# A change to a kernel

A Trainium2 kernel in raw Bass. Each change is traced through the code before it is run; then its result is given, and at the end why.

## The inputs

From the reference program:

~~~python
D_MODEL = 1024
BATCH = 1
SEQ = 512
DEPTH = 1
CTX_LEN = 256
GRID_W = 64
CONV_DIM = D_MODEL
CONV_K = 31
SSM_EXPAND = 2
SSM_INNER = SSM_EXPAND * D_MODEL
SSM_HEAD_DIM = 64
SSM_HEADS = SSM_INNER // SSM_HEAD_DIM
SSM_GROUPS = 8
SSM_HPG = SSM_HEADS // SSM_GROUPS
SSM_STATE = 128
SSM_CONV_K = 5
SSM_CHUNK = 128
SSM_GN = SSM_GROUPS * SSM_STATE
XBC_DIM = SSM_INNER + 2 * SSM_GN
D_FF = 4 * D_MODEL
N_BRANCH = 2
COL_XBC = 0
COL_DT = COL_XBC + XBC_DIM
COL_Z = COL_DT + 2 * SSM_HEADS
COL_GLU = COL_Z + SSM_INNER
COL_GATE = COL_GLU + 2 * CONV_DIM
PROJ_DIM = COL_GATE + N_BRANCH * D_MODEL
EPS = 1e-6
F32 = jnp.float32
_first_inputs = first_inputs
_narrow_inputs = first_inputs
HEAD_DIM = 64
RWKV_HEADS = 8
RWKV_WIDTH = RWKV_HEADS * HEAD_DIM
ATT_Q_HEADS = 8
ATT_KV_HEADS = 2
ATT_GROUP = ATT_Q_HEADS // ATT_KV_HEADS
ATT_WIDTH = ATT_Q_HEADS * HEAD_DIM
KV_WIDTH = ATT_KV_HEADS * HEAD_DIM
WINDOW = 128
BLOCK = 128
DECAY_LORA = 32
ICLR_LORA = 32
GATE_LORA = 96
def setup_inputs(seed=0):
    out = dict(first_inputs(seed))
    for name, value in second_inputs(seed + 1).items():
        if name != "x":
            out[name + "_2"] = value
    for name, value in third_inputs(seed + 2).items():
        if name != "x":
            out[name + "_3"] = value
    return out
def setup_inputs(seed=0):
    import zlib
    import numpy as np
    out = dict(_drawn_inputs(seed))
    spreads = {}
    factors = {'ssm_d': 8.0,
     'gm_ln_g_3': 25.981,
     'gm_ln_b_3': 28.152,
     'gm_b_s_3': 26.518,
     'fox_b_f_3': 48.616,
     'final_norm_g_3': 21.494,
     'ffn_norm_g_3': 3.256,
     'fox_w_o_3': 13.679,
     'ffn_conv_b_3': 3.16,
     'fox_w_qkvf_3': 4.993}
    for name, (base, spread) in spreads.items():
        noise = np.random.default_rng([zlib.crc32(name.encode()), seed]).standard_normal(out[name].shape)
        drawn = base * np.exp(spread * noise) if base else spread * noise
        out[name] = __import__('jax').numpy.asarray(drawn.astype(out[name].dtype))
    for name, factor in factors.items():
        out[name] = (out[name] * factor).astype(out[name].dtype)
    return out
~~~

## The kernel

This version passes the check below. Parts that the changes do not touch are left out, as marked.

~~~python
import math
from contextlib import ExitStack, contextmanager
from itertools import islice
import concourse.bass as bass
from concourse import mybir
F32 = mybir.dt.float32
F32R = mybir.dt.float32r
ALU = mybir.AluOpType
ACT = mybir.ActivationFunctionType
AX = mybir.AxisListType
P = 128
D = 1024
DB = D // P
T = 512
TC = 256
EPS = 1e-6
RING = 4
SLOT = 2048
class Order:
    def __init__(self, eng, sem):
        self.eng, self.sem, self.n = eng, sem, 0
        self.at = None
# ... lines 23 to 32 left out
    def then(self, ins):
        self.wait(self.tick(ins))
    @contextmanager
    def loop(self, iters, per):
        base = self.n
# ... lines 38 to 43 left out
class Stage:
    def __init__(self, nc, name):
        self.nc, self.name, self.ctx, self.sems = nc, name, ExitStack(), []
    def sb(self, name, shape, dtype=F32):
        return self.ctx.enter_context(self.nc.sbuf_tensor(f"{self.name}_{name}", shape, dtype))
    def sb_twice(self, name, shape):
        with self.nc.sbuf_tensor(f"{self.name}_{name}", shape, F32) as whole:
            pass
        return whole, self.sb(f"{name}_low", shape, F32R)
    def banks(self, n):
        return [self.ctx.enter_context(self.nc.psum_tensor(f"{self.name}_bank{k}", [P, 512], F32)) for k in range(n)]
    def sem(self, name):
        self.sems.append(self.nc.alloc_semaphore(f"{self.name}_{name}"))
        return self.sems[-1]
# ... lines 58 to 62 left out
    def __init__(self):
        self.rows, self.first, self.loads = 0, {}, []
    def add(self, name, *pieces):
        n = pieces[0][1].shape[0]
        self.first[name] = self.rows
# ... lines 68 to 81 left out
    pass
# ... lines 83 to 88 stand in the diff
    core.mean_of_head = sb("mean_of_head", [P, P])
    core.eps = sb("eps", [P, 1])
    core.resid = sb("resid", [P, DB, T])
# ... lines 92 to 120 left out
    core.columns = sb("columns", [P, par.tiles * P])
    core.mod = sb("mod", [P, 6 * DB, 2])
    core.cond = sb("cond", [P, DB, 2])
    core.eps2 = sb("eps_squared", [P, 1])[:]
    core.small, core.small_used = sb("small", [P, T]), 0
    core.few = lambda n, rows=P: few_columns(core, n, rows)
    arena = core.arena = Arena(nc, "arena", ARENA)
    core.xs, core.ssm_gate = arena.f(XS_AT, XB), arena.f(SSM_GATE_AT, DB)
    core.tokens_high, core.tokens_low = arena.r(Front.HIGH_AT, DB), arena.r(TOKENS_AT, DB)
    flat = arena.f(FLATS_AT, ATT_AT - FLATS_AT).rearrange("p b t -> p (b t)")
    wide = 3 * RWB * (T + 1)
    core.shifted = flat[:, 0:wide].rearrange("p (b t) -> p b t", b=3 * RWB)
    core.lora = flat[:, wide:wide + 2 * (T + 1)].rearrange("p (b t) -> p b t", b=2)
    left = wide + 2 * (T + 1)
    core.masks = {"joins": flat[:, left:left + (1 + len(LEVELS)) * P].rearrange("p (n t) -> p n t", t=P)}
# ... lines 136 to 138 left out
        core.masks[name] = flat[:, left:left + P]
        left += P
    core.masks["window"] = arena.f(WINDOW_AT, 2).rearrange("p b (c t) -> p (b c) t", t=2 * P)
    core.att = arena.f(ATT_AT, RWB + 2)
    core.att_low, core.att_high = arena.r(SECOND_AT + RWB, RWB), arena.r(SECOND_AT + 5 * RWB, RWB)
    core.r7 = {n: arena.f(SECOND_AT + k * RWB, RWB) for k, n in enumerate(("lw", "en", "bonus", "g", "eg", "a", "kk", "kn"))}
# ... lines 145 to 149 left out
def column(core, name, k=0, n=1):
    first = core.par.first[name]
# ... lines 152 to 154 left out
SSM_GROUPS, SSM_HPG, SSM_P, SSM_N = 8, 4, 64, 128
SSM_HEADS = SSM_GROUPS * SSM_HPG
SSM_INNER = SSM_HEADS * SSM_P
XB = SSM_INNER // P
BB = SSM_GROUPS
CH = T // P
CCH = TC // P
COL_DT = SSM_INNER + 2 * SSM_GROUPS * SSM_N
COL_Z = COL_DT + 2 * SSM_HEADS
COL_GLU = COL_Z + SSM_INNER
COL_GATE = COL_GLU + 2 * D
CONV_K, SHORT_K = 31, 5
SEG = 64
# ... lines 168 to 174 stand in the diff
        arena = core.arena
        self.small, self.used = arena.f(self.SMALL_AT, self.SMALL_BLOCKS).rearrange("p b t -> p (b t)"), 0
        self.upto, self.since = self.columns(P), self.columns(P)
        prelude = arena.f(self.PRELUDE_AT, 1)[:, 0, :]
        self.ones, self.after, self.before = (prelude[:, n * P:(n + 1) * P] for n in range(3))
        H2 = 2 * SSM_HEADS
        small = lambda chunks: self.columns(chunks * H2).rearrange("p (c h) -> p c h", c=chunks)
        self.dt_tm, self.cum, self.grow, self.to_end, self.over, self.to_end_c = (small(n) for n in (CH + CCH, CH, CH, CH, CH, CCH))
        steps = arena.f(self.MIX_AT, 3)
        self.cum_t = steps[0:SSM_HEADS, 0:2, :]
        self.dta_tm = steps[:, 2, 0:(CH + CCH) * H2].rearrange("p (c h) -> p c h", h=H2)
# ... lines 186 to 196 left out
        for src, bank in ((dt, banks[0]), (dta, banks[1])):
# ... lines 198 to 200 left out
    def sum_steps(self, pe, banks):
        H = SSM_HEADS
        pe.wait_ge(self.pre_taken, 2)
        pe.wait_ge(self.made, 4)
        cum, rest, whole, context = self.parts(banks)
# ... lines 206 to 221 left out
    def sum_rows(self, pe, banks):
        H = SSM_HEADS
# ... lines 224 to 242 left out
    def decays(self, act, banks):
        cum, rest, whole, context = self.parts(banks)
        act.wait_ge(self.pre_taken, 3)
        for out, src in ((self.to_end, rest), (self.over, whole), (self.to_end_c, context)):
            act.activation(out, src, ACT.Exp).then_inc(self.pre_exp, 1)
        act.activation(self.grow, self.cum, ACT.Exp).then_inc(self.pre_exp, 1)
    def store_rows(self, act, cum_dram):
        act.wait_ge(self.pre_taken, 5)
        act.dma_start(cum_dram, self.cum_t).then_inc(self.cum_out, 16)
    def build(self, pool, order):
        for m in (self.ones, self.upto, self.since, self.after, self.before):
            mark = order.tick(pool.memset(m, 1.0))
# ... lines 255 to 261 stand in the diff
    W = R * SSM_P
# ... lines 263 to 266 left out
    d_all, skip = masks.columns(H), masks.columns(XB)
    dt_tm, cum, grow, to_end, over, to_end_c = masks.dt_tm, masks.cum, masks.grow, masks.to_end, masks.over, masks.to_end_c
    cum_rows, b_g, c_g = arena.f(M.ROWS_AT, 2 * R), arena.f(M.B_AT, 1)[:, 0, :], arena.f(M.C_AT, 1)[:, 0, :]
    x_tm, b_tm, xc_tm = per_chunk(M.X_TM_AT, 2, W), per_chunk(M.B_TM_AT, 1, P), per_chunk(M.XC_TM_AT, 1, W)
    xc_g = per_chunk(M.XC_AT, 1, TC)
    bc_g, bc_tm = arena.f(M.BC_AT, 1)[:, 0, 0:TC], arena.f(M.BC_AT, 1)[:, 0, TC:2 * TC].rearrange("p (c t) -> p c t", t=P)
    xdt, xend = [per_chunk(M.XDT_AT + 2 * d, 2, W) for d in range(2)], [per_chunk(M.XEND_AT + 2 * d, 2, W) for d in range(2)]
    xcend, cbm = [per_chunk(M.XCEND_AT + d, 1, W) for d in range(2)], [per_chunk(M.CBM_AT + d, 1, P) for d in range(2)]
    mix = arena.f(M.MIX_AT, 2 * R).rearrange("p k (c t) -> p k c t", c=CH)
# ... lines 276 to 279 left out
    high, low = core.tokens_high, core.tokens_low
    banks = st.banks(8)
    turn, cb_bank, side_banks, context_bank = banks[0:2], banks[2], banks[3:5], banks[5]
    token_banks = (*turn, context_bank, banks[6], banks[7])
    step_banks, off_banks = (banks[6], banks[7], cb_bank), (context_bank, banks[6], banks[7], cb_bank)
    lat = lambda k: (high[:, k, :], low[:, k, :])
    job = lambda first: Work(w_in[:, first:first + P], [lat], (DB,), P, by="act")
# ... lines 287 to 293 stand in the diff
    segs, exps, mixes, state_done, states, outer = (sem(n) for n in ("segments", "decays", "mixes", "state_products", "states", "outer_states"))
    diag_done, off_done, ys, y_turned, y_used, z_silu, outs = (sem(n) for n in (
        "diagonal_products", "off_products", "y_sums", "y_turned", "y_used", "z_silu", "group_out"))
    b_in, c_in, xc_in, bc_in = (sem(f"{what}_in") for what in ("b_group", "c_group", "x_context", "b_context"))
    v_order = sem("vector_order")
    by_head = lambda ap: ap.rearrange("p c (r x) -> p c r x", r=R)
    GATE_EARLY, GATE_LATE = 3, 6
    def heads(buf, c0, c1, d, g):
        return buf[:, c0:c1, g * R + d * H:g * R + d * H + R].unsqueeze(3).to_broadcast([P, c1 - c0, R, SSM_P])
    with nc.Block() as block:
        @block.sync
        def _(sp):
            def load_b_and_context(g):
                sp.dma_start(b_g, bc_dram[:, g, :]).then_inc(b_in, 16)
                sp.dma_start(xc_g, cxb_dram[:, g * GB:(g + 1) * GB, :]).then_inc(xc_in, 16)
                sp.dma_start(bc_g, cxb_dram[:, XB + g, :]).then_inc(bc_in, 16)
            def load_c(g):
                sp.dma_start(c_g, bc_dram[:, BB + g, :]).then_inc(c_in, 16)
# ... lines 312 to 323 stand in the diff
                load_b_and_context(g)
                for k in range(2 * R):
# ... lines 326 to 328 left out
                    load_row(g, k)
                flow.load(sp, jobs[3 * g + 2:3 * g + 3])
# ... lines 331 to 336 stand in the diff
                for n, src in enumerate(pieces):
                    ins = pe.transpose(token_banks[k][:, n * P:(n + 1) * P], src, core.ident[:])
                ins.then_inc(turned, 1)
# ... lines 340 to 349 left out
            for g in range(G):
# ... lines 351 to 363 stand in the diff
                    for c in range(CCH):
                        ins = pe.matmul(context_bank[:, d * W:(d + 1) * W], bc_tm[:, c, :], xcend[d][:, c, :], start=c == 0, stop=c == CCH - 1)
                ins.then_inc(state_done, 1)
                flow.multiply(pe, z_jobs[g][1])
                pe.wait_ge(weighted, 4 * g + 4)
                for j in range(CH - 1):
                    for d in range(2):
                        c = j if d == 0 else CH - 1 - j
                        ins = pe.matmul(step_banks[j][:, d * W:(d + 1) * W], b_tm[:, c, :], xend[d][:, c, :], start=True, stop=True)
                    ins.then_inc(state_done, 1)
                pe.wait_ge(mixes, 8 * g + 8)
                for c in range(CH):
                    for d in range(2):
                        for r in range(R):
                            b, half = divmod(r, 2)
                            rows = slice(half * SSM_P, (half + 1) * SSM_P)
# ... lines 380 to 389 left out
                for c in range(CH):
                    pe.wait_ge(ys, 4 * g + c + 1)
                    for b in range(GB):
# ... lines 393 to 398 stand in the diff
                flow.wait_product(act, gate_jobs[g], 0)
                act.activation(ssm_gate[:, g, :], flow.bank(gate_jobs[g], 0), ACT.Sigmoid).then_inc(flow.emptied["act"], 1)
# ... lines 401 to 408 stand in the diff
            def segment(g, k):
                d, r = divmod(k, R)
                h = g * R + d * H + r
                act.wait_ge(rows_in[k], 16 * (g + 1))
                for c in range(CH):
                    ins = act.activation(seg[:, k, c, :], seg[:, k, c, :], ACT.Relu, scale=-1.0, bias=cum[:, c, h:h + 1])
                ins.then_inc(segs, 1)
                act.wait_ge(segs, 8 * g + k + 1)
                act.activation(seg[:, k, :, :], seg[:, k, :, :], ACT.Exp, scale=-1.0).then_inc(exps, 1)
# ... lines 418 to 422 left out
            def outer_states(g):
                act.wait_ge(state_done, 4 * g + 1)
                act.activation(state[0][:, 0, :], context_bank[:, 0:W], ACT.Copy).then_inc(outer, 1)
                act.activation(state[1][:, CH - 1, :], context_bank[:, W:2 * W], ACT.Copy).then_inc(outer, 1)
# ... lines 427 to 443 stand in the diff
                    outer_states(0)
                for k in range(2 * R):
                    if g + 1 < G:
# ... lines 447 to 484 stand in the diff
                    dve.tensor_tensor(mix[:, k, :, :], seg[:, k, :, :], cbm[k // R], ALU.mult).then_inc(mixes, 1)
                flow.split_low(dve, 3 * g + 2)
                dve.wait_ge(context_weighted, 2 * g + 2)
                dve.wait_ge(outer, 2 * g + 2)
                for j in range(CH - 1):
# ... lines 490 to 498 left out
                    dve.sem_inc(states, 1)
                for c in range(CH):
# ... lines 501 to 503 left out
                    factor = grow[:, c, :].rearrange("p (d h) -> p d h", d=2)[:, :, g * R:(g + 1) * R]
                    order.then(dve.tensor_tensor(by_head(off), off_banks[c][:, :].rearrange("p (d r x) -> p d r x", d=2, r=R),
# ... lines 506 to 511 stand in the diff
                    mark = order.tick(dve.scalar_tensor_tensor(x_b, x_b, skip[:, g * GB + b:g * GB + b + 1], turn[b][:, :], ALU.mult, ALU.add))
                order.wait(mark)
# ... lines 514 to 525 stand in the diff
RW = 512
# ... lines 527 to 537 left out
FIRST_JOIN = 1 + len(LEVELS)
# ... lines 539 to 542 left out
    rows = lambda half: slice(64 * half, 64 * half + 64)
# ... lines 544 to 551 left out
    order.then(pool.affine_select(out=window[:, :, P:2 * P], in_=window[:, :, P:2 * P], compare_op=ALU.is_ge, fill=NEG,
                                  base=0, pattern=[[0, CH], [-1, P]], channel_multiplier=1))
    order.then(pool.affine_select(out=full, in_=full, compare_op=ALU.is_ge, fill=0.0, base=0, pattern=[[1, P]], channel_multiplier=-1))
    order.then(pool.tensor_copy(same[0], core.ident[:]))
    order.then(pool.memset(upto, 0.0))
    for half in range(2):
# ... lines 558 to 561 left out
        now, before = same[(n + 1) % 2], same[n % 2]
        order.then(pool.memset(now, 1.0))
        grid = now.rearrange("p (b t) -> p b t", t=m)
        order.then(pool.affine_select(out=grid, in_=grid, compare_op=ALU.is_ge, fill=0.0, base=0, pattern=[[-m, P // m], [0, m]], channel_multiplier=1))
        order.then(pool.affine_select(out=grid, in_=grid, compare_op=ALU.is_ge, fill=0.0, base=m - 1, pattern=[[m, P // m], [0, m]], channel_multiplier=-1))
# ... lines 567 to 571 left out
    by_block, ident = masks["by_block"], core.ident
# ... lines 573 to 575 left out
    nc, ins = core.nc, core.ins
    st = Stage(nc, "branch")
    r7, masks = core.r7, core.masks
    y, y_att = r7["lw"], r7["en"]
    NH2 = NH // 2
    shifted, att, arena = core.shifted, core.att, core.arena
    flat = lambda ap: ap.rearrange("p b t -> p (b t)")
# ... lines 583 to 586 left out
    joins, upper, upto, ident = by_block[:, 0:FIRST_JOIN, :], FIRST_JOIN + 1, FIRST_JOIN + 2, masks["by_block"][:, 0, HEAD:P]
# ... lines 588 to 596 left out
    b_tm, k_tm, v_tm = (arena.f(place + 7 + n, 1)[:, 0, :] for n in range(3))
# ... lines 598 to 603 left out
    banks = st.banks(8)
# ... lines 605 to 607 left out
    sem = st.sem
# ... lines 609 to 611 left out
    turned, token_major = sem("factors_turned"), sem("factors_token_major")
# ... lines 613 to 620 left out
    rows = lambda par: slice(64 * par, 64 * par + 64)
# ... lines 622 to 937 left out
FIRST_AT, RING_AT, WORK_AT, SECOND_AT, EXTRA_AT, NORMED_AT, ARENA = 0, 32, 44, 50, 72, 82, 98
XS_AT, TOKENS_AT, SSM_GATE_AT = 0, 16, 24
FLATS_AT, ATT_AT, WINDOW_AT, LORA_AT = 0, 17, 23, 25
class Arena:
    def __init__(self, nc, name, blocks):
        self.nc, self.name, self.blocks, self.pieces = nc, name, blocks, 0
    def piece(self, first, n, dtype):
        assert first + n <= self.blocks
        self.pieces += 1
        with ExitStack() as ctx:
# ... lines 948 to 954 stand in the diff
        return self.piece(first, n, F32R)
class Work:
    def __init__(self, w, rhs, cuts, cols, by, m=P, ready=None, tokens=False, plain=False, widths=None, ready_at=0):
        self.plain, self.widths, self.ready_at = plain, widths or (T,) * len(rhs), ready_at
        self.w, self.rhs, self.cuts, self.cols, self.by, self.m, self.ready, self.tokens = w, rhs, cuts, cols, by, m, ready, tokens
        self.parts, self.units = len(cuts), len(rhs)
        self.steps = w.shape[1] // cols * self.parts
        self.first_row = [sum(cuts[:n]) for n in range(self.parts)]
        assert sum(cuts) * P == w.shape[0] and max(cuts) * cols <= STEP_COLS and (tokens or cols <= P)
    def blocks(self, s):
        return s // self.parts * self.units
# ... lines 966 to 973 stand in the diff
        self.high = [flat(arena.r(first + per * (RING + n), per)) for n in range(self.AHEAD)]
        self.landed = [st.sem(f"weights_landed{s}") for s in range(RING)]
        self.products, self.high_done, self.low_done = st.sem("products_done"), st.sem("weights_high"), st.sem("weights_low")
# ... lines 977 to 982 stand in the diff
            j.step0, j.done0, j.bank0, j.opens, j.unit_done = len(self.steps), done[j.by], served, [], {}
            for s in range(j.steps):
# ... lines 985 to 988 left out
                for u in range(j.units):
# ... lines 990 to 995 left out
                    if s % j.parts == j.parts - 1:
                        done[j.by] += 1
                        held[(served + j.blocks(s) + u) % len(banks)] = (j.by, done[j.by])
# ... lines 999 to 1004 stand in the diff
    def load(self, sp, jobs, first=0, end=None):
# ... lines 1006 to 1034 stand in the diff
    def multiply(self, pe, j, after=None, ks=None):
        for s in range(j.steps):
            g = j.step0 + s
            q = self.splits_before[g]
# ... lines 1039 to 1045 stand in the diff
                    by, count = j.opens[n]
                    pe.wait_ge(self.emptied[by], count)
                out = self.bank(j, n)
                for k in ks or range(kb):
# ... lines 1050 to 1052 left out
                    first, last = part == 0 and k == 0, part == j.parts - 1 and k == kb - 1
# ... lines 1054 to 1064 left out
    def wait_emptied(self, eng, j, n):
        eng.wait_ge(self.emptied[j.by], j.done0 + n + 1)
class Region:
    def __init__(self, core, name, banks):
        self.core, self.arena, self.st = core, core.arena, Stage(core.nc, name)
        self.banks = self.st.banks(8)
        self.flow_banks = self.banks[0:banks]
        self.acc, self.rms, self.factor, self.scaled = (core.arena.f(WORK_AT + n, 1)[:, 0, :] for n in (0, 3, 4, 5))
        self.squares = [core.arena.f(WORK_AT + n, 1)[:, 0, :] for n in (1, 2)]
        self.normed, self.normed_second = core.arena.f(NORMED_AT, DB), core.arena.f(NORMED_AT + DB, DB)
        self.high, self.low = core.arena.r(NORMED_AT, DB), core.arena.r(NORMED_AT + DB, DB)
        self.few = core.few
# ... lines 1077 to 1090 stand in the diff
    def __init__(self, core, x, ctx_in, u_dram, bc_dram, cxb_dram, masks):
        self.masks = masks
        self.core, self.x, self.ctx_in, self.u_dram, self.bc_dram, self.cxb_dram = core, x, ctx_in, u_dram, bc_dram, cxb_dram
        nc, arena, ins = core.nc, core.arena, core.ins
        st = self.st = Stage(nc, "front")
        sem = st.sem
        flat = lambda ap: ap.rearrange("p b t -> p (b t)")
# ... lines 1098 to 1100 left out
        self.raw = flat(arena.f(self.RAW_AT, 2))[:, 0:core.par.tiles * P].rearrange("p (n t) -> p n t", t=P)
# ... lines 1102 to 1104 left out
        self.high, self.low = core.tokens_high, core.tokens_low
# ... lines 1106 to 1108 left out
        self.bc, self.cxb = arena.f(self.BC_AT, 4), of_context(arena.f(self.CXB_AT, 4))
# ... lines 1110 to 1116 left out
        self.banks = st.banks(8)
        self.ada_banks, self.mod_banks = self.banks[5:7], (self.banks[7], self.banks[4])
# ... lines 1119 to 1127 left out
        self.turned, self.taken, self.chosen = sem("turned"), sem("turned_taken"), sem("chooser_ready")
# ... lines 1129 to 1142 left out
        w_in, w_ada = ins["w_in"][0], ins["w_ada"][0]
# ... lines 1144 to 1168 left out
        self.flow = Flow(st, arena, self.RING_AT, self.banks[0:4], [j for kind, n, j in units])
    def padded_u(self, b):
        return self.halves[b // 4][:, b % 4, :, :]
    def sync(self, sp):
        flow = self.flow
# ... lines 1174 to 1187 left out
        flow.load(sp, [j for kind, n, j in self.units[2:4]])
        sp.dma_start(self.tokens[:, 4:6, :], self.ctx_in.rearrange("(b p) d -> p b d", p=P)).then_inc(self.context_in, 16)
        load_params(self.late_params, self.late_params_in)
        last = [kind for kind, n, j in self.units].index("c") + 4
        flow.load(sp, [j for kind, n, j in self.units[4:last]])
        for b in range(DB):
            if b in self.POOL_B:
                sp.wait_ge(self.pool_conv, (self.POOL_B.index(b) + 1) * (CONV_K - 1))
            else:
# ... lines 1197 to 1202 stand in the diff
        pool.memset(self.raw, 0.0).then_inc(self.zeroed, 1)
        pool.memset(core.ident[:], 0.0).then_inc(self.zeroed, 1)
# ... lines 1205 to 1209 left out
        for half in range(2):
            rows = slice(64 * half, 64 * half + 64)
# ... lines 1212 to 1217 left out
        for half in self.halves:
            pool.memset(half, 0.0).then_inc(self.padded, 1)
        order = Order(pool, self.pool_conv)
# ... lines 1221 to 1228 left out
    def tensor(self, pe):
        core, flow, units = self.core, self.flow, self.units
# ... lines 1231 to 1266 left out
        flow.multiply(pe, units[0][2], ks=range(0, 4))
# ... lines 1268 to 1271 left out
        flow.multiply(pe, units[1][2], ks=range(0, 4))
# ... lines 1273 to 1281 left out
        for at, (kind, i, j) in enumerate(units):
# ... lines 1283 to 1302 left out
            if (kind, i) in self.context_of:
# ... lines 1304 to 1309 left out
                for b in range(CCH):
# ... lines 1311 to 1316 stand in the diff
        if i >= 2:
# ... lines 1318 to 1324 left out
    def modulation(self, pe, i, j):
        flow = self.flow
        if i >= 2:
# ... lines 1328 to 1335 stand in the diff
        if i != self.FIRST_ADA:
# ... lines 1337 to 1357 left out
        core, flow, units, par = self.core, self.flow, self.units, self.core.par
        order = Order(act, self.a_order)
# ... lines 1360 to 1478 left out
        core = self.core
# ... lines 1480 to 1501 left out
        core, flow, order = self.core, self.flow, Order(act, self.dt_parts)
# ... lines 1503 to 1507 left out
        order.n = 0
# ... lines 1509 to 1672 left out
def front_blocks(core, x, ctx_in, scratch, dt, dta, masks):
    front = Front(core, x, ctx_in, scratch["long_conv"], scratch["bc"], scratch["context"], masks)
    front.dt, front.dta, front.cum_dram = dt, dta, scratch["cum"]
    with core.nc.Block() as block:
        @block.sync
        def _(sp):
            front.sync(sp)
        @block.gpsimd
        def _(pool):
            front.pool(pool)
        @block.tensor
        def _(pe):
            front.tensor(pe)
        @block.scalar
        def _(act):
            front.scalar(act)
        @block.vector
# ... lines 1690 to 1695 stand in the diff
        self.acc, *self.squares, self.first = (core.arena.f(EXTRA_AT + n, 1)[:, 0, :] for n in range(4))
class Handoff:
    def __init__(self, rg, name, weight, from_done, whole=False, before=None):
        self.rg, self.core, self.weight, self.from_done, self.whole, self.before = rg, rg.core, weight, from_done, whole, before
        sem = lambda what: rg.st.sem(f"{name}_{what}")
        self.high_done, self.low_done, self.squared, self.added = sem("high"), sem("low"), sem("squared"), sem("added")
        self.summed, self.rooted, self.ready = sem("summed"), sem("rooted"), sem("factor")
        self.per = 2 if before else 1
        self.sums = self.per * (DB - 1) + (1 if before else 0)
# ... lines 1705 to 1761 left out
    def __init__(self, rg, name, w_gate, w_up, w_down):
        self.rg, sem = rg, lambda what: rg.st.sem(f"{name}_{what}")
        arena = rg.arena
        self.whole, self.low, self.high = arena.f(FIRST_AT, F2B), arena.r(FIRST_AT, F2B), arena.r(SECOND_AT, F2B)
        self.silu_done, self.high_done, self.low_done, self.resid_done = sem("silu"), sem("hidden_high"), sem("hidden_low"), sem("resid")
        self.order = sem("vector_order")
        self.gate = Work(w_gate, [self.operand], (DB,), P, by="dve", ready=self.wait_operand)
        self.up = Work(w_up, [self.operand], (DB,), P, by="dve")
        self.down = Work(w_down, [lambda k: (self.high[:, k, :], self.low[:, k, :])], (8, 7, 7), P, by="dve",
                        ready=lambda pe, k: pe.wait_ge(self.low_done, k + 1))
        self.jobs = [self.gate, self.up, self.down]
# ... lines 1773 to 2187 left out
    def load(self, sp):
        flow, cum_k = self.flow, self.cum_k
        flow.load(sp, [self.fj, self.qj])
        sp.wait_ge(self.cum_ready, 1)
        sp.dma_start(self.cum_dram, self.cum).then_inc(self.cum_out, 16)
        flow.load(sp, [self.kj])
        sp.wait_ge(self.cum_out, 16)
        sp.dma_start(cum_k.rearrange("p h t -> p (h t)"),
                     self.cum_dram.rearrange("(o h) t -> o (h t)", o=1).to_broadcast([P, FH * T])).then_inc(self.spread, 16)
        flow.load(sp, [self.vj, self.outj])
# ... lines 2198 to 2392 left out
    def __init__(self, rg, result):
        self.rg, self.result = rg, result
        sem = lambda what: rg.st.sem(f"finish_{what}")
        self.out = rg.arena.f(FIRST_AT, 2 * CH).rearrange("p (c h) t -> p c h t", c=CH)
        self.turned, self.taken, self.sent = sem("turned"), [sem("taken_by_scalar"), sem("taken_by_vector")], sem("sent")
# ... lines 2398 to 2461 left out
    def load(self, sp):
        self.flow.load(sp, [self.gatej], 0, RING)
        sp.dma_start(self.u, self.u_dram).then_inc(self.u_in, 16)
        self.flow.load(sp, [self.gatej], RING)
        self.flow.load(sp, self.jobs[1:])
# ... lines 2467 to 2704 left out
    def load(self, sp):
        flow, ins = self.flow, self.rg.core.ins
        flow.load(sp, [self.wa, self.xg])
        a = slice(LORA_W, LORA_W + LORA_A)
        for place, name in ((self.up[0:LORA_W, 0, :], "rwkv_w_lora_up_2"), (self.up[a, 0, :], "rwkv_a_lora_up_2"), (self.up[0:LORA_G, 1, :], "rwkv_g_lora_up_2")):
            sp.dma_start(place, ins[name][0]).then_inc(self.lora_in, 16)
        flow.load(sp, [self.rkv, self.attj, self.gate])
# ... lines 2712 to 2911 left out
class Join:
# ... lines 2913 to 2934 left out
    def load(self, sp):
        self.flow.load(sp, [self.attj], 0, RING)
        for half in (1, 0):
            sp.dma_start(self.gates[:, half * DB:(half + 1) * DB, :], self.gates_dram[:, half * DB:(half + 1) * DB, :]).then_inc(self.gates_in[half], 16)
        self.flow.load(sp, [self.attj], RING)
        self.flow.load(sp, self.jobs[1:])
# ... lines 2941 to 2987 left out
    def vector(self, dve):
# ... lines 2989 to 3016 left out
        for n in range(rwkvj.steps):
# ... lines 3018 to 3021 left out
            dve.tensor_tensor(gates[:, n, :], gates[:, n, :], gates[:, DB + n, :], ALU.add).then_inc(self.added, 1)
            dve.wait_ge(self.rounded, n + 1)
            dve.tensor_tensor(self.merged_low[:, n, :], gates[:, n, :], self.merged_high[:, n, :].bitcast(F32), ALU.subtract).then_inc(self.ready, 1)
        for n in range(outj.steps):
            flow.wait_product(dve, outj, n)
            dve.tensor_tensor(resid[:, n, :], flow.bank(outj, n), resid[:, n, :], ALU.add).then_inc(flow.emptied["dve"], 1)
            flow.wait_emptied(dve, outj, n)
# ... lines 3029 to 3041 stand in the diff
                        before=NormBefore(core, lambda k: column(core, "final_norm_w", k)))
    to_mix = Handoff(rg, "into_mix", lambda k: column(core, "mix_norm_2", k), swiglu.resid_done)
# ... lines 3044 to 3147 left out
def build(nc, ins, result):
    dram = lambda name, shape: nc.dram_tensor(name, shape, F32).ap()
    scratch = {"long_conv": dram("scratch_long_conv", [P, DB, T]), "bc": dram("scratch_b_and_c", [P, 2 * BB, T]),
               "context": dram("scratch_context", [P, XB + BB, TC]), "cum": dram("scratch_cum", [SSM_HEADS, 2, T])}
    gates = dram("scratch_gates", [P, GB2, T])
# ... lines 3153 to 3160 stand in the diff
    import numpy as np
# ... lines 3162 to 3169 left out
    result = nc.dram_tensor("result", [1, T, D], F32, kind="ExternalOutput").ap()
# ... lines 3171 to 3173 left out
~~~

## The check

Each version is built for the chip and then run in the instruction-level simulator with its race detector on. The run must end, and the outputs must be finite and agree with the reference within bounds. A version can fail by a data race, a semaphore race, a deadlock, NaN or inf, wrong values, a read of memory that it has not written, or a refusal by the build. The simulator fills memory that was never written with NaN and refuses most reads of bytes that still belong to an earlier tile.

## Change 1, to the kernel above

~~~diff
--- before.py
+++ after.py
@@ -83,6 +83,7 @@
 def allocate_core(nc, ctx, ins):
     core = Core()
     core.nc, core.ins = nc, ins
+    core.first_weights = {name: [nc.alloc_semaphore(f"{name}_first_weights{n}") for n in range(count)] for name, count in (("ssd", 2), ("middle", 3))}
     sb = lambda name, shape: ctx.enter_context(nc.sbuf_tensor(name, shape, F32))
     core.ident = sb("ident", [P, P])
     core.mean_of_width = sb("mean_of_width", [P, P])
@@ -168,7 +169,7 @@
 NSEG = T // SEG
 PAD, SPAD = CONV_K // 2, SHORT_K // 2
 class Recurrence:
-    STATE_AT, RING_AT, ROWS_AT, MIX_AT, B_AT, C_AT = 32, 36, 48, 56, 64, 65
+    STATE_AT, RING_AT, ROWS_AT, MIX_AT, B_AT, C_AT = 44, 32, 48, 56, 64, 65
     X_TM_AT, B_TM_AT, XC_TM_AT, XC_AT, BC_AT, XDT_AT, XEND_AT, XCEND_AT, CBM_AT, Z_AT, SMALL_AT = 74, 76, 77, 78, 79, 80, 84, 88, 90, 92, 94
     SMALL_BLOCKS, PRELUDE_AT = 4, 86
     def __init__(self, core):
@@ -255,7 +256,7 @@
         order.wait(mark)
         for m, step, cmp in ((self.upto, 1, ALU.is_ge), (self.since, -1, ALU.is_ge), (self.after, -1, ALU.is_gt), (self.before, 1, ALU.is_gt)):
             pool.affine_select(out=m, in_=m, compare_op=cmp, fill=0.0, base=0, pattern=[[step, P]], channel_multiplier=-step).then_inc(self.made, 1)
-def ssd_stage(core, masks, cum_dram, bc_dram, cxb_dram):
+def ssd_stage(core, masks, cum_dram, bc_dram, cxb_dram, base):
     nc, arena, w_in = core.nc, core.arena, core.ins["w_in"][0]
     st = Stage(nc, "ssd")
     H, G, R, M = SSM_HEADS, SSM_GROUPS, SSM_HPG, Recurrence
@@ -287,7 +288,7 @@
     z_jobs = [[job(COL_Z + g * W + b * P) for b in range(GB)] for g in range(G)]
     gate_jobs = [job(COL_GATE + D + g * P) for g in range(G)]
     jobs = [j for g in range(G) for j in (*z_jobs[g], gate_jobs[g])]
-    flow = Flow(st, arena, M.RING_AT, side_banks, jobs)
+    flow = Flow(st, arena, M.RING_AT, side_banks, jobs, base, core.first_weights["ssd"])
     sem = st.sem
     skip_in, rows_in = sem("skip_in"), [sem(f"cum_row_in{k}") for k in range(2 * R)]
     turned, taken, weighted, context_weighted, cb_done = (sem(n) for n in ("turned", "turned_taken", "x_weighted", "context_weighted", "cb_products"))
@@ -312,12 +313,13 @@
             def load_row(g, k):
                 d, r = divmod(k, R)
                 sp.dma_start(cum_rows[:, k, :], cum_dram[g * R + r:g * R + r + 1, d, :].to_broadcast([P, T])).then_inc(rows_in[k], 16)
+            for k in range(2):
+                load_row(0, k)
             load_b_and_context(0)
             load_c(0)
-            flow.load(sp, jobs[0:2])
-            for k in range(2 * R):
+            for k in range(2, 2 * R):
                 load_row(0, k)
-            flow.load(sp, jobs[2:RING])
+            flow.load(sp, jobs[0:RING])
             sp.dma_start(d_all, core.ins["ssm_d"].to_broadcast([P, H])).then_inc(skip_in, 16)
             for g in range(1, G):
                 sp.wait_ge(cb_done, g)
@@ -331,6 +333,7 @@
                 sp.wait_ge(off_done, 4 * g)
                 load_c(g)
                 flow.load(sp, jobs[3 * g + 3:3 * g + 4])
+            flow.fetch(sp, core.first_weights["middle"], [w_in[:, COL_GATE + b * P:COL_GATE + (b + 1) * P] for b in range(3)])
         @block.tensor
         def _(pe):
             def turned_bank(g, k, pieces):
@@ -351,13 +354,16 @@
                 if g:
                     pe.wait_ge(y_used, g)
                 turned_tokens(g)
+                if g == 0:
+                    flow.multiply(pe, z_jobs[0][0])
                 turned_rest(g)
                 pe.wait_ge(c_in, 16 * (g + 1))
                 for c in range(CH):
                     t = slice(c * P, (c + 1) * P)
                     ins = pe.matmul(cb_bank[:, t], b_g[:, t], c_g[:, t], start=True, stop=True)
                 ins.then_inc(cb_done, 1)
-                flow.multiply(pe, z_jobs[g][0])
+                if g:
+                    flow.multiply(pe, z_jobs[g][0])
                 pe.wait_ge(context_weighted, 2 * g + 2)
                 pe.wait_ge(taken, 5 * g + 5)
                 for d in range(2):
@@ -393,6 +399,8 @@
                         ins = pe.matmul(turn[b][:, c * P:(c + 1) * P], y_tm[:, c, b * P:(b + 1) * P], core.ident[:], start=False, stop=c == CH - 1)
                 ins.then_inc(y_turned, 1)
                 flow.multiply(pe, gate_jobs[g], ks=range(GATE_LATE, DB))
+            for n in range(2):
+                pe.matmul(cb_bank[:, :], core.ident[:], core.resid[:, 0, :], start=True, stop=True)
         @block.scalar
         def _(act):
             def gate(g):
@@ -401,8 +409,8 @@
             def keep_z(g, b):
                 flow.wait_product(act, z_jobs[g][b], 0)
                 act.activation(z[:, b, :], flow.bank(z_jobs[g][b], 0), ACT.Copy).then_inc(flow.emptied["act"], 1)
-            def keep_turned(g):
-                for k, out in enumerate((x_tm[:, 0:2, :], x_tm[:, 2:4, :], b_tm, xc_tm, bc_tm)):
+            def keep_turned(g, first=0, end=5):
+                for k, out in tuple(enumerate((x_tm[:, 0:2, :], x_tm[:, 2:4, :], b_tm, xc_tm, bc_tm)))[first:end]:
                     act.wait_ge(turned, 5 * g + k + 1)
                     out = out.rearrange("p c w -> p (c w)")
                     act.activation(out, token_banks[k][:, 0:out.shape[-1]], ACT.Copy).then_inc(taken, 1)
@@ -427,17 +435,25 @@
             def second_z(g):
                 keep_z(g, 1)
                 flow.split_high(act, 3 * g + 3)
+            def silu_z(g):
+                flow.wait_emptied(act, z_jobs[g][1], 0)
+                act.activation(z, z, ACT.Silu).then_inc(z_silu, 1)
             for g in range(G):
-                keep_turned(g)
                 if g:
+                    keep_turned(g)
                     flow.split_high(act, 3 * g + 1)
+                    silu_z(g - 1)
                     gate(g - 1)
                     first_z(g)
                     outer_states(g)
                 else:
                     flow.split_high(act, 0)
+                    keep_turned(0, 0, 2)
                     flow.split_high(act, 1)
-                    for k in range(2 * R):
+                    for k in range(2):
+                        segment(0, k)
+                    keep_turned(0, 2, 5)
+                    for k in range(2, 2 * R):
                         segment(0, k)
                         if k == 2:
                             first_z(0)
@@ -447,38 +463,43 @@
                         segment(g + 1, k)
                     if k == (R if g else 1):
                         second_z(g)
-                flow.wait_emptied(act, z_jobs[g][1], 0)
-                act.activation(z, z, ACT.Silu).then_inc(z_silu, 1)
+            silu_z(G - 1)
             gate(G - 1)
         @block.vector
         def _(dve):
             order = Order(dve, v_order)
             flow.split_low(dve, 0)
-            dve.wait_ge(skip_in, 16)
-            for half in range(2):
-                rows = slice(64 * half, 64 * half + 64)
-                order.then(dve.tensor_copy(skip[rows, :], d_all[rows, half::2]))
+            def make_skip():
+                dve.wait_ge(skip_in, 16)
+                for half in range(2):
+                    rows = slice(64 * half, 64 * half + 64)
+                    order.then(dve.tensor_copy(skip[rows, :], d_all[rows, half::2]))
             def group_out(g):
                 dve.wait_ge(z_silu, g + 1)
                 x_group = xs[:, g * GB:(g + 1) * GB, :]
                 dve.tensor_tensor(x_group, x_group, z, ALU.mult).then_inc(outs, 1)
+            def weigh_ends(g):
+                for d in range(2):
+                    dve.wait_ge(weighted, 4 * g + d + 1)
+                    dve.tensor_tensor(by_head(xend[d]), by_head(xdt[d]), heads(to_end, 0, CH, d, g), ALU.mult).then_inc(weighted, 1)
             for g in range(G):
                 dve.wait_ge(taken, 5 * g + 2)
                 for d in range(2):
                     dve.tensor_tensor(by_head(xdt[d]), by_head(x_tm), heads(dt_tm, 0, CH, d, g), ALU.mult).then_inc(weighted, 1)
+                if g == 0:
+                    flow.split_low(dve, 1)
+                    weigh_ends(0)
                 dve.wait_ge(taken, 5 * g + 4)
                 for d in range(2):
                     dve.tensor_tensor(by_head(xcend[d]), by_head(xc_tm), heads(to_end_c, 0, CCH, d, g), ALU.mult).then_inc(context_weighted, 1)
-                if g:
-                    group_out(g - 1)
                 dve.wait_ge(cb_done, g + 1)
                 view = cb_bank[:, :].rearrange("p (c t) -> p c t", c=CH)
                 for d, m in enumerate((upto, since)):
                     cb_mark = order.tick(dve.tensor_tensor(cbm[d], view, m.unsqueeze(1).to_broadcast([P, CH, P]), ALU.mult))
-                flow.split_low(dve, 3 * g + 1)
-                for d in range(2):
-                    dve.wait_ge(weighted, 4 * g + d + 1)
-                    dve.tensor_tensor(by_head(xend[d]), by_head(xdt[d]), heads(to_end, 0, CH, d, g), ALU.mult).then_inc(weighted, 1)
+                if g:
+                    flow.split_low(dve, 3 * g + 1)
+                    group_out(g - 1)
+                    weigh_ends(g)
                 order.wait(cb_mark)
                 for k in range(2 * R):
                     dve.wait_ge(exps, 8 * g + k + 1)
@@ -506,6 +527,8 @@
                                                  factor.unsqueeze(3).to_broadcast([P, 2, R, SSM_P]), ALU.mult))
                     dve.tensor_tensor(y_tm[:, c, :], off[:, 0, :], off[:, 1, :], ALU.add).then_inc(ys, 1)
                 flow.split_low(dve, 3 * g + 3)
+                if g == 0:
+                    make_skip()
                 dve.wait_ge(y_turned, g + 1)
                 for b in range(GB):
                     x_b = xs[:, g * GB + b, :]
@@ -514,12 +537,13 @@
                 dve.sem_inc(y_used, 1)
             group_out(G - 1)
     st.close()
+    return flow.slot(len(flow.steps))
 def first_block(core, scratch):
     ins, arena = core.ins, core.arena
     flat = lambda n: arena.f(Front.DT_AT + 2 * n, 2).rearrange("p b t -> p (b t)")[0:2 * SSM_HEADS, 0:T + TC]
     dt, dta, masks = flat(0), flat(1), Recurrence(core)
-    front_blocks(core, ins["x"][0], ins["ctx"][0], scratch, dt, dta, masks)
-    ssd_stage(core, masks, scratch["cum"], scratch["bc"], scratch["context"])
+    last = front_blocks(core, ins["x"][0], ins["ctx"][0], scratch, dt, dta, masks)
+    return ssd_stage(core, masks, scratch["cum"], scratch["bc"], scratch["context"], last.slot(len(last.steps)))
 F2 = 2816
 F2B = F2 // P
 HEAD = 64
@@ -948,7 +972,7 @@
             if first:
                 ctx.enter_context(self.nc.sbuf_tensor(f"{self.name}_before{self.pieces}", [P, first, T], F32, align_bytes=SLOT))
             held = ctx.enter_context(self.nc.sbuf_tensor(f"{self.name}{self.pieces}", [P, n, T], dtype, align_bytes=SLOT))
-        return held[:]
+        print("PIECE", self.pieces, first, n, dtype); return held[:]
     def f(self, first, n):
         return self.piece(first, n, F32)
     def r(self, first, n):
@@ -966,8 +990,9 @@
 STEP_COLS = 1024
 class Flow:
     AHEAD = 2
-    def __init__(self, st, arena, first, banks, jobs):
+    def __init__(self, st, arena, first, banks, jobs, base=0, fetched=()):
         per = STEP_COLS // T
+        self.base, self.fetched, landings, self.landing = base, fetched, [0] * RING, []
         flat = lambda ap: ap.rearrange("p b t -> p (b t)")
         self.raw = [flat(arena.f(first + per * n, per)) for n in range(RING)]
         self.low = [flat(arena.r(first + per * n, per)) for n in range(RING)]
@@ -977,6 +1002,12 @@
         self.emptied = {"act": st.sem("banks_emptied_by_scalar"), "dve": st.sem("banks_emptied_by_vector")}
         self.banks, self.jobs, self.steps = banks, jobs, []
         count, done, served, held = 0, {"act": 0, "dve": 0}, 0, [None] * len(banks)
+        for g in range(sum(j.steps for j in jobs)):
+            if g < len(fetched):
+                self.landing.append((fetched[g], 16))
+            else:
+                landings[self.slot(g)] += 16
+                self.landing.append((self.landed[self.slot(g)], landings[self.slot(g)]))
         self.unit_after, self.split_steps, self.splits_before = [0], [], []
         for j in jobs:
             j.split0 = len(self.split_steps)
@@ -999,6 +1030,16 @@
                         j.unit_done[j.blocks(s) + u] = count
                 self.unit_after.append(count)
             served += 0 if j.plain else j.steps // j.parts * j.units
+    def slot(self, g):
+        return (g + self.base) % RING
+    def wait_landed(self, eng, g):
+        eng.wait_ge(*self.landing[g])
+    def fetch(self, sp, sems, sources):
+        for n, (sem, src) in enumerate(zip(sems, sources)):
+            g = len(self.steps) + n
+            sp.wait_ge(self.products, self.unit_after[g - RING + 1])
+            k, cols = src.shape[0] // P, src.shape[1]
+            sp.dma_start(self.raw[self.slot(g)][:, 0:k * cols].rearrange("p (k n) -> p k n", k=k), src.rearrange("(k p) n -> p k n", p=P)).then_inc(sem, 16)
     def shape(self, g):
         j, s = self.steps[g]
         return j.cuts[s % j.parts], j.cols
@@ -1006,29 +1047,31 @@
         for j in jobs:
             for s in range(first, end or j.steps):
                 g = j.step0 + s
+                if g < len(self.fetched):
+                    continue
                 if g >= RING:
                     sp.wait_ge(self.products, self.unit_after[g - RING + 1])
                 group, part = divmod(s, j.parts)
                 kb, k0 = j.cuts[part], j.first_row[part]
                 src = j.w.rearrange("(k p) n -> p k n", p=P)[:, k0:k0 + kb, group * j.cols:(group + 1) * j.cols]
-                dst = self.raw[g % RING][:, 0:kb * j.cols].rearrange("p (k n) -> p k n", k=kb)
-                sp.dma_start(dst, src).then_inc(self.landed[g % RING], 16)
+                dst = self.raw[self.slot(g)][:, 0:kb * j.cols].rearrange("p (k n) -> p k n", k=kb)
+                sp.dma_start(dst, src).then_inc(self.landed[self.slot(g)], 16)
     def split_high(self, act, q):
         if q >= len(self.split_steps):
             return
         g = self.split_steps[q]
-        act.wait_ge(self.landed[g % RING], (g // RING + 1) * 16)
+        self.wait_landed(act, g)
         if q >= self.AHEAD:
             act.wait_ge(self.products, self.unit_after[self.split_steps[q - self.AHEAD] + 1])
         kb, cols = self.shape(g)
-        act.activation(self.high[q % self.AHEAD][:, 0:kb * cols], self.raw[g % RING][:, 0:kb * cols], ACT.Copy).then_inc(self.high_done, 1)
+        act.activation(self.high[q % self.AHEAD][:, 0:kb * cols], self.raw[self.slot(g)][:, 0:kb * cols], ACT.Copy).then_inc(self.high_done, 1)
     def split_low(self, dve, q):
         if q >= len(self.split_steps):
             return
         g = self.split_steps[q]
         dve.wait_ge(self.high_done, q + 1)
         kb, cols = self.shape(g)
-        dve.tensor_tensor(self.low[g % RING][:, 0:kb * cols], self.raw[g % RING][:, 0:kb * cols],
+        dve.tensor_tensor(self.low[self.slot(g)][:, 0:kb * cols], self.raw[self.slot(g)][:, 0:kb * cols],
                           self.high[q % self.AHEAD][:, 0:kb * cols].bitcast(F32), ALU.subtract).then_inc(self.low_done, 1)
     def bank(self, j, n):
         return self.banks[(j.bank0 + n) % len(self.banks)][0:j.m, 0:j.cols if j.tokens else j.widths[n % j.units]]
@@ -1039,7 +1082,7 @@
             pe.wait_ge(self.low_done, q + 1)
             part = s % j.parts
             kb, k0 = j.cuts[part], j.first_row[part]
-            w_high, w_low = (b[:, 0:kb * j.cols].rearrange("p (k n) -> p k n", k=kb) for b in (self.high[q % self.AHEAD], self.low[g % RING]))
+            w_high, w_low = (b[:, 0:kb * j.cols].rearrange("p (k n) -> p k n", k=kb) for b in (self.high[q % self.AHEAD], self.low[self.slot(g)]))
             for u in range(j.units):
                 n = j.blocks(s) + u
                 if part == 0 and j.opens[n]:
@@ -1077,14 +1120,14 @@
         self.factor_t, self.rms_t = core.few(CH), core.few(CH)
 GROUP = P // 4
 class Front:
-    DT_AT, RING_AT, WHOLE_AT, BC_AT, PROD_AT, CONTEXT_AT, EV_AT, COND_AT, HIGH_AT = 32, 36, 48, 48, 52, 56, 64, 65, 66
+    DT_AT, RING_AT, WHOLE_AT, BC_AT, PROD_AT, CONTEXT_AT, EV_AT, COND_AT, HIGH_AT = 44, 32, 48, 48, 52, 56, 64, 65, 66
     PAD_AT, CXB_AT, SQUARES_AT, RAW_AT = 74, 90, 94, 96
     GLU_ORDER, POOL_B, DVE_B = (0, 1, 2, 3, 4, 5, 6, 7), (0, 2, 4, 6), (1, 3, 5, 7)
     WIDE = SEG + 2 * PAD
     FIRST_ADA, ADA = 8, 24
     TURN_BANKS, SPREAD_BANK = (5, 6, 4, 3, 0, 1, 2, 0), 3
     TURNED_BY_SCALAR = (5, 6)
-    EARLY_TILES, FIRST_WEIGHTS, LATE_TILES_AFTER = 4, 8, 10
+    EARLY_TILES, FIRST_WEIGHTS, LATE_TILES_AFTER, IDLE_PRODUCTS = 4, 8, 10, 6
     FIRST_ORDER = (0, 4, 1, 5, 2, 6, 3, 7)
     PRODUCTS, SCALED_BY_VECTOR = 4, 2
     FIRST_SLOTS = (66, 68, 70, 72, 24, 26, 28, 30, 56, 58, 60, 62, 86, 88, 90, 92)
@@ -1197,6 +1240,8 @@
                 sp.wait_ge(self.v_conv, self.DVE_B.index(b) + 1)
             sp.dma_start(self.u_dram[:, b:b + 1, :], self.u[:, b:b + 1, :]).then_inc(self.u_sent, 16)
         flow.load(sp, [j for kind, n, j in self.units[last:]])
+        w_in = self.core.ins["w_in"][0]
+        flow.fetch(sp, self.core.first_weights["ssd"], [w_in[:, COL_Z + b * P:COL_Z + (b + 1) * P] for b in range(2)])
         sp.wait_ge(self.u_sent, 16 * DB)
     def pool(self, pool):
         core = self.core
@@ -1311,6 +1356,8 @@
                     ins = pe.transpose(self.half(k)[:, b * P:(b + 1) * P], self.tokens[:, 4 + b, k * P:(k + 1) * P], core.ident[:])
                 ins.then_inc(self.context_turned, 1)
         self.columns(pe, self.ADA - 1)
+        for n in range(self.IDLE_PRODUCTS):
+            pe.matmul(self.ada_banks[0][:, :], core.ident[:], core.resid[:, 0, :], start=True, stop=True)
     def half(self, n):
         return self.ada_banks[n % 2][:, 0:256]
     def first_modulation(self, pe, i):
@@ -1328,8 +1375,8 @@
             pe.wait_ge(self.mod_out, i - 1)
         for part in range(2):
             g = j.step0 + part
-            pe.wait_ge(flow.landed[g % RING], (g // RING + 1) * 16)
-            w = flow.raw[g % RING].rearrange("p (k n) -> p k n", k=4)
+            flow.wait_landed(pe, g)
+            w = flow.raw[flow.slot(g)].rearrange("p (k n) -> p k n", k=4)
             for k in range(4):
                 ins = pe.matmul(self.half(i)[GROUP * k:GROUP * (k + 1), :], self.cond[:, 4 * part + k, :], w[:, k, :], start=part == 0, stop=part == 1)
             ins.then_inc(flow.products, 1)
@@ -1690,6 +1737,7 @@
         def _(dve):
             front.vector(dve)
     front.st.close()
+    return front.flow
 class NormBefore:
     def __init__(self, core, weight):
         self.weight = weight
@@ -3029,13 +3077,13 @@
             dve.sem_inc(self.resid_done, 1)
             self.out.vector(dve, n)
             flow.split_low(dve, outj.step0 + n + 2)
-def middle_blocks(core, u_dram, gates_dram):
+def middle_blocks(core, u_dram, gates_dram, base):
     nc, ins = core.nc, core.ins
     rg = Region(core, "middle", 5)
     merge, mlp = Merge(rg, u_dram), Mlp(rg)
     swiglu = Swiglu(rg, "swiglu1", ins["ffn1_w_gate_2"][0], ins["ffn1_w_up_2"][0], ins["ffn1_w_down_2"][0])
     mix = Mix(rg, gates_dram)
-    flow = Flow(rg.st, rg.arena, RING_AT, rg.flow_banks, [j for stage in (merge, mlp, swiglu, mix) for j in stage.jobs])
+    flow = Flow(rg.st, rg.arena, RING_AT, rg.flow_banks, [j for stage in (merge, mlp, swiglu, mix) for j in stage.jobs], base, core.first_weights["middle"])
     weight, made = rg.few(DB), rg.st.sem("both_weights")
     to_mlp = Handoff(rg, "into_mlp", None, merge.resid_done)
     to_swiglu = Handoff(rg, "into_swiglu1", lambda k: weight[:, k:k + 1], mlp.resid_done,
@@ -3153,8 +3201,8 @@
     fox_cum = dram("scratch_fox_cum", [FH, T])
     with ExitStack() as ctx:
         core = allocate_core(nc, ctx, ins)
-        first_block(core, scratch)
-        middle_blocks(core, scratch["long_conv"], gates)
+        base = first_block(core, scratch)
+        middle_blocks(core, scratch["long_conv"], gates, base)
         branch_stage(core)
         later_blocks(core, gates, result, fox_cum)
 def kernel(**inputs):
~~~

### Trace

1. Hunks in order.
- `allocate_core`: five persistent semaphores, two "ssd" and three "middle".
- `Recurrence`: `STATE_AT` 32→44, `RING_AT` 36→32. `Front`: `DT_AT` 32→44, `RING_AT` 36→32.
- `ssd_stage` takes `base` and passes it with the fetched semaphores to `Flow`; the sync queue loads rows 0 and 1 first and ends with `flow.fetch` for middle.
- PE: group 0's first z product moves before `turned_rest`; two idle products go into `cb_bank`.
- ACT: `keep_turned` is split for group 0; `silu_z` moves into the next group.
- DVE: `make_skip` is late; `weigh_ends` is early for group 0; `group_out(g-1)` moves after `cbm`.
- `ssd_stage`, `first_block` and `front_blocks` return bases or flows.
- `piece` prints a line at build time.
- `Flow`: `base`, `landing`, `slot`, `wait_landed`, `fetch`; `load` skips fetched steps.
- `Front`: fetch of two weights, six idle products into `ada_banks[0]`, modulation through `wait_landed`.
- `middle_blocks` takes `base`.

2. Arena map. `per` = 1024/512 = 2, so raw and low occupy 32..39 and high 40..43. In Front, dt and dta take 44..47 through `Front.DT_AT + 2 * n`. `WHOLE_AT` is 48, and `FIRST_SLOTS` names 24..31, 56..63, 66..73 and 86..93, none in 32..47. In ssd the state takes 44..47 and rows start at 48. Middle's `RING_AT` is 32, equal to both. Do fetched bytes survive a stage change? The ssd pieces printed lie outside 32..43, and middle's `WORK_AT` is 44. The addresses agree.

3. Do slots agree across stages? Let front have L steps, base 0. Fetch n goes to slot (L+n)%4; ssd's base is `last.slot(len(last.steps))` = L%4, so ssd step n reads (n+L)%4, the same. ssd has 8·3 = 24 jobs of one step each, so its return is (24+base)%4 = base, and middle step n uses (n+base)%4, where fetch wrote (24+n+base)%4. They agree for n = 0, 1, 2.

4. Can fetch overwrite a live slot? In ssd, n=0 waits `unit_after[21]`, meaning steps 0..20 have finished; step 20 is the last tenant of that slot. n=2 waits `unit_after[23]`, covering step 22. Step 23's slot is not fetched. A finished product implies its split has read raw and written low. Front uses the same formula. No wait depends on later SP work, so no cycle arises.

5. Semaphore counts. ssd g=0 and 1 wait their own fetched semaphore ≥ 16, one DMA each. `landings` skips them: slot(0) first counts at g=4 (16), g=8 (32); slot(2) at g=2 (16), g=6 (32). `load` increments in that same pattern, since `if g < len(self.fetched): continue` precedes the DMA. Successive loads on one slot are separated by the products wait, so two DMAs never share a count in flight. The skill's page on DMA says only the full 16 means landed; each wait is for a full multiple. In middle, step 3 loads without a products wait because g<RING; its slot's last ssd user, step 23, ended before the stage close.

6. Are the weights the right ones? ssd job 0 and 1 are `COL_Z + b*P`, equal to the front fetch, with K=8, 128 columns. For middle the fetch brings `COL_GATE + b*P`; the line defining `gatej` is left out. ssd's own gate takes `COL_GATE + D`, which leaves the first D columns to merge. Nothing printed contradicts it.

7. Group 0 chain, for deadlock. ACT: `split_high(0)` waits only the fetched weight. DVE: `split_low(0)` waits high_done 1. PE: `turned_tokens(0)`, then the z product with low_done 1 into `side_banks[0]` = banks[3], apart from token banks 0, 1, 5, 6, 7. ACT then takes turned 0 and 1, giving taken 2, then `split_high(1)`. DVE writes xdt, then `split_low(1)` waits high_done 2: met. `weigh_ends(0)` waits weighted 1, then 2; DVE is strict FIFO, so those are xdt's. ACT's segments 0 and 1 wait rows_in[0] and [1], loaded first. `keep_turned(0, 2, 5)` waits PE's `turned_rest`, which follows a product already fed. `first_z(0)` still meets k == 2 because the loop runs from 2. It closes.

8. Group 1 (middle trip). DVE: xdt, xcend, cbm after cb_done 2, then `split_low(4)` needing high_done 5. ACT: `keep_turned(1)`, `split_high(4)` waiting the product of split step 2 (group 0's gate, finished late in group 0), then `silu_z(0)`, gate(0), `first_z(1)`. `group_out(0)` waits z_silu 1, produced before any ACT wait on `outs`. PE's second z product wants low_done 5, given before `group_out`. No cycle. The silu reads z behind `wait_emptied` of z job 1, its last writer. The lines of `first_z` that would hold back the rewrite of z for `outs` are left out; the order among silu, group_out and first_z is kept. Last trip: `silu_z(7)` and `gate(7)` follow the loop, then `group_out(7)` waits z_silu 8.

9. Was something lost by moving `xend` in later groups? It still follows `cb_done` g+1, which PE issues after its previous group's products. xcend is unchanged. In group 0 there is no earlier reader.

10. `skip`: is it read before `make_skip`? Its only printed reader is the `scalar_tensor_tensor` after y_turned, and `make_skip` precedes it in group 0 with `order.then` waiting each copy. Closed.

11. Idle products in ssd write `cb_bank`, also `off_banks[3]`. Its last reader is DVE's off multiply at c=3, g=7, inside `order.then` before `.then_inc(ys, 1)`; PE waited ys 4·7+3+1 = 32. The cbm and step readers come earlier. No collision. Operands are fp32 SBUF [128,128] and [128,512], output 512 fp32, one bank.

12. Idle products in Front write all 512 columns of banks[5] while `half` uses 256. Who read that bank last? Modulation 22 uses it (22%2=0), and modulation 23 uses banks[6]. `columns(pe, 23)` is called just before; its lines, and those telling which banks `sum_steps` and `decays` are given, are left out. Column 22's copy-out must precede its own turning on PE, so the ada readers are ordered; a late ACT read of step sums in bank 5 cannot be excluded from print. The operand `resid[:, 0, :]`: its writer in Front is left out too; the tokens PE has already multiplied descend from a filled input.

13. Builder: `landing` uses `self.slot`, with base set on the second line of `__init__` and `self.landed` above the loop. The print before `return` is harmless. Semaphore totals cannot be formed.

14. Weighing: no fault follows from printed lines. The riskiest new access is the idle product into `ada_banks[0]`, closed as far as printed by the preceding `self.columns(pe, self.ADA - 1)`; next is the cross-stage fetch, closed by `eng.wait_ge(*self.landing[g])`. The forecast is a pass, with a PSUM race in Front as the remaining possibility.

Verdict before the run: it passes the check (chance of passing: 80 in 100).

### Result

The version read memory that it had not written, or went out of bounds.

~~~text
RuntimeError: Attempt to read data for sbuf tensor arena86 (id: 184) accessed memory that's potentially conflicting with
  - arena55 (line 974, 
~~~

## Trying a fix

The message says that a read through `arena86` met bytes still held by `arena55`, a piece made in `Arena.piece` (line 974); the text is cut there. Each `Flow` makes its own `self.raw` with `arena.f`. The new `flow.fetch` in Front writes two slots of blocks 32 to 39 through Front's pieces, while `split_high` in ssd reads them through new ones; ssd's `load` skips those steps, so nothing writes them again. The two numbers lie 31 apart: ten flow pieces, eighteen printed ssd pieces and, likely, three left out. Equal addresses are not enough: writer and reader need one tensor. The fetch from ssd to middle has the same slip. Keeping the raw pieces per `first` in the arena cures both, since all three rings start at 32, and retains the prefetch.

~~~diff
--- before.py
+++ after.py
@@ -966,4 +966,5 @@
     def __init__(self, nc, name, blocks):
         self.nc, self.name, self.blocks, self.pieces = nc, name, blocks, 0
+        self.rings = {}
     def piece(self, first, n, dtype):
         assert first + n <= self.blocks
@@ -995,5 +996,7 @@
         self.base, self.fetched, landings, self.landing = base, fetched, [0] * RING, []
         flat = lambda ap: ap.rearrange("p b t -> p (b t)")
-        self.raw = [flat(arena.f(first + per * n, per)) for n in range(RING)]
+        if first not in arena.rings:
+            arena.rings[first] = [flat(arena.f(first + per * n, per)) for n in range(RING)]
+        self.raw = arena.rings[first]
         self.low = [flat(arena.r(first + per * n, per)) for n in range(RING)]
         self.high = [flat(arena.r(first + per * (RING + n), per)) for n in range(self.AHEAD)]
~~~

The fetch and the next stage's splits now name the same raw tensor, at both stage changes, and each fetch fills all 1024 columns of its slot. Addresses, counts and waits are unchanged, and the space total stays the same. Later flows at 32 also share the pieces but load them before reading. The remaining risk is a second fault behind this one, such as a race on an idle product's bank or the delayed `silu_z`. Chance of passing: 82 in 100.

The patched version failed with a data race.

~~~text
PsumBankConflict: PSUM bank conflict (core 0): PE WRITE(ssd_bank2) and the earlier DVE READ(ssd_bank2) both use PSUM bank 2, partitions 0-31, and nothing orders them: the earlier instruction is DVE instruction #485 and engine PE is only synchronized with DVE instructions through #483. Two engines may not access one 2048-byte PSUM bank within the same 32-partition quadrant at the same time, reads included and whether or not their bytes overlap (here partitions 0-127 on DVE and 0-127 on PE): the bank is one single-ported RAM per partition and the hardware does not arbitrate. On trn2 the NEFF runs to completion and NRT reports TRAINIUM_NC_ERROR_TYPE_PSUM_COLLISION (NRT_EXEC_COMPLETED_WITH_ERR, code 1004), a colliding read can return corrupted data and a colliding Activation or DVE write is mostly dropped; measured for every pairing of a PE write, an Activation read or write and a DVE read or write in one block, clean across quadrants and across banks. Order the two with a semaphore wait, or put them on different banks. (neuron-cc's scheduler fences such pairs, in a pass concourse does n
~~~

### A second try, on top of the first

The first fault is gone: the fetched weights are read and ssd reaches its group products, where a fault that the refused read hid now shows. The likely pair of lines is group 0's `cbm` products, the first DVE readers of `cb_bank` (ssd_bank2), and PE's step product at j = 2, whose `step_banks[2]` is the same bank. PE waits `context_weighted` 2, which fits DVE #483, and `weighted` 4. Before the change `weighted` 4 came after `cbm`; now `weigh_ends(0)` runs first, so PE may write while DVE still reads at #485. The message is cut after that. PE needs a later DVE mark. `mixes` 1 follows `order.wait(cb_mark)`, so it covers both reads and leaves `weigh_ends(0)` early. In groups 1 to 7 the call still follows `cbm`.

~~~diff
--- before.py
+++ after.py
@@ -373,4 +373,6 @@
                 flow.multiply(pe, z_jobs[g][1])
                 pe.wait_ge(weighted, 4 * g + 4)
+                if g == 0:
+                    pe.wait_ge(mixes, 1)
                 for j in range(CH - 1):
                     for d in range(2):
~~~

The wait orders both `cbm` reads before PE's next write of bank 2. It adds no cycle: the first mix needs `exps` 1, which the scalar queue gives in `segment(0, 0)`, and `cb_done` 1, which PE has already signalled. Later `mixes` increments come from the same queue in order, and no count changes. A further fault in the left-out lines or at the change to middle remains possible. Chance of passing: 84 in 100.

The patched version passed the check.

The pass confirms both cures in the simulator, not on a chip. The first patch alone did not pass, and the second was not run without it. That `cbm` was the pair stays an inference, borne out by the pass. The `mixes` wait gives up group 0's overlap of step products 0 and 1 with the `cbm` reads and first mix; only product 2 writes `cb_bank`. That later flows start at 32 and load before reading rests on left-out lines.

## Why change 1 failed

The check refuses most reads of bytes that still belong to an earlier tile; before the change each flow loaded its own `raw`. That fault would not harm a chip: the slots agree, and the split waits for the full 16, at which the DMA page of the Trainium skill says the data has landed. The second could, when the two accesses meet: its PSUM page says a TensorE write beside a VectorE read of one bank and quadrant raises `PSUM_COLLISION`. The `cbm`-before-`weigh_ends` order prevented it.

The trace in hindsight. Step 2 went wrong. It asked "Do fetched bytes survive a stage change?" and closed with "The addresses agree", assuming that equal addresses are enough. Steps 3 and 5 settled slots and counts, never under which tensor the bytes were written. Step 14 repeats the error where it calls the cross-stage fetch closed by `eng.wait_ge(*self.landing[g])`: that wait proves that the data landed, not that the reader's tensor owns the bytes.

Step 9 also closed too soon: "In group 0 there is no earlier reader" holds for `xend` itself, but the step did not ask which other reads `weighted` had been ordering. It looked at the buffer that was moved and not at `cb_bank`, which `step_banks[2]` names again. The second run reported a race on that bank, and the patched version, with one more wait on PE, passed.

To carry over. When a change lets one stage write bytes that the next stage reads, check that the reader names the tensor that the writer named, since this simulator refuses most reads otherwise; on a chip the same address and a wait that orders the two are enough. When a producer is moved earlier, check which other reads its semaphore had been ordering.
